# A change to a kernel

A Trainium2 kernel in raw Bass. Each change is traced through the code before it is run; then its result is given, and at the end why.

## The inputs

From the reference program:

~~~python
D_MODEL = 1024
BATCH = 1
SEQ = 256
DEPTH = 2
N_A_LAYERS = (DEPTH + 1) // 2
N_B_LAYERS = DEPTH - N_A_LAYERS
HEAD_DIM = 64
MEM_HEADS = 4
MEM_WIDTH = MEM_HEADS * HEAD_DIM
PRIMARY_WIDTH = D_MODEL - MEM_WIDTH
B_HEADS = PRIMARY_WIDTH // HEAD_DIM
CONV_CH = PRIMARY_WIDTH
CONV_WIDTH = 31
D_FF = 256 * ((8 * D_MODEL // 3 + 255) // 256)
MOBA_BLOCK = 256
MOBA_TOPK = 3
Q_CHUNK = 16
ROPE_THETA = 500000.0
ROPE_DIM = HEAD_DIM // 4
EPS = 1e-6
DEPTH_2 = 1
N_HEADS_A = 4
HEAD_DIM_A = 64
W_A = N_HEADS_A * 2 * HEAD_DIM_A
N_HEADS_B = 4
HEAD_DIM_B = D_MODEL // 8
W_B = N_HEADS_B * HEAD_DIM_B
CONV_W = 4
Q_BLOCK = 128
MLSTM_CHUNK = 64
N_IN = 4 * W_A + 5 * W_B + 2 * N_HEADS_B + 2 * D_MODEL
_drawn_inputs = setup_inputs
def setup_inputs(seed=0):
    out = dict(first_inputs(seed))
    for name, value in second_inputs(seed + 1).items():
        if name != "x":
            out[name + "_2"] = value
    return out
def setup_inputs(seed=0):
    import zlib
    import numpy as np
    out = dict(_drawn_inputs(seed))
    spreads = {}
    factors = {'ffn1_norm_g': 7.608,
     'mix_norm_g': 7.482,
     'mem_norm_g': 8.0,
     'mem_q_norm_g': 8.0,
     'mem_k_norm_g': 8.0,
     'ffn2_norm_g': 8.0,
     'a_ln_g': 48.816,
     'a_ln_b': 41.936,
     'kv_norm_g': 35.354,
     'k_norm_g': 35.449,
     'b_q_norm_g': 40.296,
     'norm_a_2': 197.76,
     'a_dw_bias': 8.0,
     'norm_pre_2': 8.0,
     'norm_post_2': 64.0,
     'b_if_2': 8.0,
     'conv_qk_2': 56.433,
     'lambda_qk_2': 8.0,
     'norm_b_2': 64.0,
     'w_a_2': 2.699,
     'w_b_2': 6.522}
    for name, (base, spread) in spreads.items():
        noise = np.random.default_rng([zlib.crc32(name.encode()), seed]).standard_normal(out[name].shape)
        drawn = base * np.exp(spread * noise) if base else spread * noise
        out[name] = __import__('jax').numpy.asarray(drawn.astype(out[name].dtype))
    for name, factor in factors.items():
        out[name] = (out[name] * factor).astype(out[name].dtype)
    return out
~~~

## The kernel

This version passes the check below. Parts that the changes do not touch are left out, as marked.

~~~python
from contextlib import ExitStack
import concourse.bass as bass
import numpy as np
from concourse import mybir
F32 = mybir.dt.float32
F32R = mybir.dt.float32r
BF16 = mybir.dt.bfloat16
I32 = mybir.dt.int32
ALU = mybir.AluOpType
ACT = mybir.ActivationFunctionType
AX = mybir.AxisListType.X
D = 1024
S = 256
# ... lines 14 to 24 left out
KLIN, QLIN, VLIN, WO1 = 234, 242, 250, 258
# ... lines 26 to 37 left out
def wide(ap, axis, n):
    v = ap.unsqueeze(axis)
    shape = list(v.shape)
    shape[axis] = n
    return v.broadcast_to(shape)
# ... lines 43 to 46 left out
def in_pairs(ap):
    return ap.rearrange("p (a b) -> p a b", a=2)
def in_heads(ap, d=64):
    return ap.rearrange("p (h d) -> p h d", d=d)
# ... lines 51 to 74 left out
    def now(self, event):
        assert self.events[self.n] == event, (self.events[self.n], event)
        self.n += 1
        return self.sem, self.by
    def at(self, event):
        return self.sem, self.value[event]
class Steps:
    def __init__(self, sem):
        self.sem, self.n = sem, 0
    def tick(self):
        self.n += 1
        return self.sem, 1
    def last(self):
# ... lines 88 to 90 left out
def weight_plan():
# ... lines 92 to 114 left out
    wo, wkv, mkv = [("w_o", l) for l in range(2)], ("w_kv", None), [("w_mem_kv", l) for l in range(2)]
# ... lines 116 to 151 left out
def buffers(nc, ctx):
    B = Space()
    def sb(name, shape, dt=F32, c=ctx):
        return c.enter_context(nc.sbuf_tensor(name, shape, dt))
    B.psum = ctx.enter_context(nc.psum_tensor("psum", [128, 8, 512], F32))
    B.bank = [B.psum[:, i, :] for i in range(8)]
    B.raw = sb("raw", [128, RAW, SLOT])
    B.whi = sb("whi", [128, SPLIT, SLOT + BESIDE], F32R)
    B.wlo = sb("wlo", [128, SPLIT, SLOT + BESIDE], F32R)
    B.acc = sb("acc", [128, 512])
    B.sqb = sb("sqb", [128, 2, 512])
    B.rowr = sb("rowr", [128, 2, S])
    B.identb = sb("identb", [128, 128], BF16)
# ... lines 165 to 168 left out
    B.maskb = sb("maskb", [128, 128], BF16)
    B.ident4 = sb("ident4", [128, 32])
    B.mhalf = sb("mhalf", [128, 16])
    x1, r1 = activations(1)
    B.x = [x0, x1]
    B.xh, B.xl = ([x[:, :, e, :] for x in (x0, x1)] for e in range(2))
    B.rh, B.rl = ([x[:, :, e, :] for x in (r0, r1)] for e in range(2))
    B.first = sb("first", [128, 80 + 8 * S])
    B.gcol = B.first[:, 0:80].rearrange("p (k g) -> p k g", k=8)
    B.hT = B.first[:, 80:80 + 8 * S].rearrange("p (k n) -> p k n", k=8)
    B.ident = sb("ident", [128, 128])
    B.ones = sb("ones", [128, 128])
    B.upper = sb("upper", [128, 128])
    B.alib = sb("alib", [128, 2, 4, S], BF16)
    B.hg = sb("hg", [128, 6, 64])
    B.small = sb("small", [128, 320])
    B.kTm = [sb(f"kTm{i}", [128, 2, S]) for i in range(2)]
    B.mkv2 = sb("mkv2", [128, 2, 2, 512])
    B.mkv = [B.mkv2[:, 0], B.mkv2[:, 1]]
    B.htmp = sb("htmp", [128, 2, 512])
# ... lines 189 to 199 left out
    mm = ExitStack()
    B.mem = sb("memt", [128, 8, S], F32, mm)
    B.memr = B.mkv2[:].rearrange("p l t n -> p l (t n)")
# ... lines 203 to 205 left out
    mx = ExitStack()
# ... lines 207 to 219 left out
    A.pbuf = [flat(B.htmp[:]), flat(A.sg[:])]
    A.ptbuf = [flat(A.gr[:]), flat(B.htmp[:])]
    mx.close()
    F1 = ffn_space(1)
    M = B.b = Space()
    kv = ExitStack()
    M.kT = sb("kT", [128, 6, S], F32, kv)
    M.vn = sb("vn", [128, 2, 768], F32, kv)
    M.cs = sb("cs", [128, 2, 2, 8], F32, kv)
    M.posi = sb("posi", [128, 2, 1], I32, kv)
    M.posf = sb("posf", [128, 2], F32, kv)
    M.freq = sb("freq", [128, 8], F32, kv)
    M.ang = sb("ang", [128, 2, 2, 8], F32, kv)
    M.rd = sb("rd", [128, 2, 2, 8], F32, kv)
    sb("even", [128, 20], F32, kv)
    F2 = ffn_space(2)
    mx = ExitStack()
    M.kn = sb("kn", [128, 2, 768], F32, mx)
    M.qn = sb("qn", [128, 2, D], F32, mx)
    M.rtmp = sb("rtmp1", [128, 2, 4, 96], F32, mx)
# ... lines 240 to 246 stand in the diff
    F3 = ffn_space(3)
    B.ffn = [F0, F1, F2, F3]
    T = B.t = Space()
    mx = ExitStack()
# ... lines 251 to 263 left out
    T.pbuf = sb("pb2", [128, 3, 512], F32, mx)
    T.ptbuf = sb("pt2", [128, 2, 256], F32, mx)
# ... lines 266 to 273 left out
def signals(nc, ctx):
    s = Space()
    def sig(name, events, by=1):
        return Signal(ctx.enter_context(nc.semaphore(name)), events, by)
    def steps(name):
        return Steps(ctx.enter_context(nc.semaphore(name)))
    T2 = range(2)
# ... lines 281 to 283 left out
    jobs = [("a", i) for i in range(2)] + [("b", i) for i in range(8)]
# ... lines 285 to 298 left out
    s.consts = sig("consts", ["ones", "ident", "upper", "identb", "mask", "half", "alib", "ident4"])
    s.fills = sig("fills", ["hc", "freq", "qk"])
    s.rstd = sig("rstd", [("n", 0), ("mem", 0), ("mem", 1), ("k0", 0), ("k0", 1), ("n", 1), ("qm", 0),
                          ("qm", 1), "ln", ("n", 2), ("k1", 0), ("k1", 1), ("n", 3), ("n", 4), ("kn", 0), ("kn", 1),
                          ("q", 0), ("q", 1), ("n", 5), ("n", 6), "ya", ("yb", 0), ("yb", 1),
                          ("out", 0), ("out", 1)])
# ... lines 305 to 311 stand in the diff
    s.pe_c = sig("pe_mix_c", ["gt", "F"] + [("xrow", t, j) for t in T2 for j in T2])
    s.zo0 = sig("zo_first_tile", range(3))
    s.att_s = sig("att_scores", jobs + jobs2)
    s.att_t = sig("att_turned", jobs + jobs2)
    s.att_v = sig("att_values", jobs + jobs2)
    s.tail = sig("out_sums", [(t, j) for t in T2 for j in T2])
    s.hi = sig("w_hi", range(SLOTS))
    s.hi0 = sig("first_hi", ["half"])
    gens = [("f0", c) for c in range(8)]
    gens += [(g, c) for g in ("mem0", "mem1") for c in range(8)]
    gens += [("m0", c) for c in range(8)]
    gens += [("o0", t, 0) for t in T2] + [("o0", c) for c in LN_ORDER]
# ... lines 324 to 335 stand in the diff
    s.g_hi = sig("ffn_hi", ffn_pairs)
    s.msq = sig("mem_squares", T2)
    s.a_sig = sig("conv_gate", range(3))
    s.cv_act = sig("conv_pe_out", CONV_PE)
    s.qm = sig("qm_rows", T2)
    s.kv = sig("mem_kv_rows", [(l, t) for l in T2 for t in T2])
    s.kT0 = sig("kT_mem", [(l, t) for l in T2 for t in T2])
    s.qT0 = sig("qT_mem", ["all"])
    s.mem_p = sig("mem_p", jobs[0:2])
# ... lines 345 to 351 left out
    s.rows_act = sig("rows_act", [("kn", 0), ("kn", 1), ("vn", 0), ("vn", 1)])
# ... lines 353 to 380 left out
                               ("q", 0), ("q", 1)])
    s.head = sig("heads", [("k0", 0), ("k0", 1), ("qm", 0), ("qm", 1), ("k1", 0), ("k1", 1), ("kn", 0), ("kn", 1),
                           ("qn", 0), ("qn", 1)])
    s.mx = sig("att_max", jobs + jobs2)
# ... lines 385 to 390 stand in the diff
    s.ln_v = sig("ln_var", ["all"])
    s.ln_mul = sig("ln_mul", LN_ORDER)
    s.ang = sig("rotary_angle", ["all"])
    s.rows_dve = sig("rows_dve", [(g, t) for t in T2 for g in ("q1", "q0")] + [("vn", 0), ("vn", 1)])
# ... lines 395 to 405 left out
    s.dve_step = steps("dve_step")
# ... lines 407 to 411 left out
def tensor_engine(nc, B, s):
    pe = nc.tensor
    bank, psum, rh, rl, ident, ones = B.bank, B.psum, B.rh, B.rl, B.ident, B.ones
    xh, xl = B.xh + B.rh[0:1], B.xl + B.rl[0:1]
    MA, MB, MC = B.a, B.b, B.t
    def mm(o, l, r, start, stop):
        return pe.matmul(o, l, r, start=start, stop=stop, skip_group_check=True)
# ... lines 419 to 423 left out
        for n, (at, b) in enumerate(NORM):
# ... lines 425 to 451 left out
    def part(x, slot, b, ks, start, stop, gen=None):
# ... lines 453 to 479 left out
    def pair(xi, k0, slot, b, ks, start, stop, gen=None):
# ... lines 481 to 493 left out
    def cols(x, K, slot, b, gen=None):
        for i, k0 in enumerate(range(0, K, 4)):
            part(x, slot + i, b, range(k0, min(K, k0 + 4)), k0 == 0, k0 + 4 >= K, gen)
    def first_use(sig, gen, c):
        if gen == "ffn":
            return
        if gen == "o0":
            if c < 6:
                pe.wait_ge(*sig.at((gen, c)))
# ... lines 503 to 510 stand in the diff
        elif gen == "mg":
            if c % 2 == 0:
                pe.wait_ge(*sig.at((gen, c // 2)))
        else:
            pe.wait_ge(*sig.at((gen, c)))
    def rows_steps(x, gen, K, slot, n, banks, tail=0, first=None, free=None):
# ... lines 517 to 544 left out
        for _ in rows_steps(*a, **k):
# ... lines 546 to 550 left out
        for tt in range(2):
# ... lines 552 to 560 left out
    def turn(src, n, gen, tt, ready, banks):
        pe.wait_ge(*ready)
        for i, c in enumerate(range(0, n, 4)):
# ... lines 564 to 566 left out
            t.then_inc(*s.pe_T.now((gen, tt, i)))
# ... lines 568 to 651 left out
        for tt in range(2):
# ... lines 653 to 674 left out
    def mix_a():
# ... lines 676 to 714 left out
        pe.wait_ge(*s.x_lo.at(("o0", 0, 0)))
        pe.wait_ge(*s.ln_sum.at("all"))
        for tt in range(2):
# ... lines 718 to 722 left out
        for _ in gm:
# ... lines 724 to 734 left out
        for tt in range(2):
# ... lines 736 to 740 left out
    def mem_turn(i):
# ... lines 742 to 749 left out
        t.then_inc(*s.att_t.now(("a", i)))
# ... lines 751 to 759 left out
    def pair_scores(i):
        b = 4 * (i % 2)
        if i >= 2:
            pe.wait_ge(*s.exp.at(("b", i - 2)))
        kw = (128 if i < 6 else S, S)
        for tt in (1, 0):
            for h in range(2):
                q = slice(64 * h, 64 * h + 64)
                k = MB.kT[q, i, 0:kw[tt]] if i < 6 else B.kTm[1][q, i - 6, :]
                t = mm(bank[b + h][:, (1 - tt) * S:(1 - tt) * S + kw[tt]], MB.qT[q, i, tt * 128:(tt + 1) * 128], k,
                       tt == 1, i >= 6)
        if i < 6:
            for h in range(2):
                for c in (128, S):
                    t = mm(bank[b + h][:, c:c + 128], B.identb[:], B.maskb[:], False, True)
        t.then_inc(*s.att_s.now(("b", i)))
    def pair_turn(i):
        if i >= 1:
# ... lines 778 to 803 stand in the diff
        pe.wait_ge(*s.h.at((4, 1)))
        rows(X1, None, 8, KLIN, 768, [[2, 3], [6, 7]])
        pe.wait_ge(*s.h.at((4, 3)))
        pe.wait_ge(*s.nv.at(4))
        gq = rows_steps(X0, "q", 8, QLIN, D, [[0, 1], [4, 5]])
        for _ in range(7):
            next(gq)
        for tt in range(2):
            pe.wait_ge(*s.rows_act.at(("kn", tt)))
# ... lines 813 to 818 left out
        for _ in gq:
            pass
        pe.wait_ge(*s.kTb.at((1, 1)))
        gv = rows_steps(X1, None, 8, VLIN, 768, [[2, 3], [6, 7]])
        for tt in range(2):
            for _ in range((3, 1)[tt]):
                next(gv)
            pe.wait_ge(*s.head.at(("qn", tt)))
            pe.wait_ge(*s.hsq.at(("q1", tt)))
            for i in range(2):
                for j in range(4):
                    t = pe.transpose(bank[4 * tt + i][:, j * 128:(j + 1) * 128],
                                     MB.qn[:, tt, (4 * i + j) * 128:(4 * i + j + 1) * 128], ident[:])
                t.then_inc(*s.pe_b.now(("qT", tt, i)))
        next(gv)
        x = B.x[1]
        pe.wait_ge(*s.qTb.at((1, 0)))
# ... lines 836 to 873 stand in the diff
        pe.wait_ge(*s.h.at((6, 3)))
        pe.wait_ge(*s.hi.at(i))
        for k in range(8):
            t = direct(bank[5][:, 0:S], h[:, k, :], l[:, k, :], 2, k, k == 0, k == 7, i if k == 0 else None)
# ... lines 878 to 880 left out
        for tt in range(2):
            t = pe.transpose(bank[5][:, tt * 8:(tt + 1) * 8], MC.oa[0:8, 0, tt * 128:(tt + 1) * 128], ident[0:8, 0:8])
        t.then_inc(*s.pe_c.now("gt"))
    def decay_sums():
# ... lines 885 to 887 left out
        mm(bank[0][:, 4:8], B.upper[:], MC.gates[:, 1, 8:12], False, True).then_inc(*s.pe_c.now("F"))
# ... lines 889 to 906 left out
    def weights_turn2(st, i):
        nk = i // 4 + 1
# ... lines 909 to 913 left out
        t.then_inc(*s.att_t.now((st, i)))
    def values2(st, i, v):
        nk = i // 4 + 1
        if i:
            pe.wait_ge(*s.att.at((st, i - 1)))
# ... lines 919 to 923 left out
    def diff_scores(i):
        tt, h = i // 4, i % 4
        kw = 128 * (tt + 1)
# ... lines 927 to 936 left out
    def mlstm_scores(i):
        tt, h = i // 4, i % 4
        kw = 128 * (tt + 1)
# ... lines 940 to 950 left out
        mm(bank[b][:, 2 * kw - 128:2 * kw], B.identb[:], B.maskb[:], False, True).then_inc(*s.att_s.now(("m", i)))
    def second():
# ... lines 953 to 994 left out
        for _ in range(3):
# ... lines 996 to 1025 left out
        for c in range(4):
# ... lines 1027 to 1030 left out
            elif c == 2:
                pe.wait_ge(*s.att.at(("m", 7)))
# ... lines 1033 to 1036 left out
    def y_turn(g, tt):
        if (g, tt) != ("ya", 0):
            before = {("ya", 1): ("ya", 0, 0), ("yb", 0): ("ya", 1, 0), ("yb", 1): ("yb", 0, 0)}[(g, tt)]
            pe.wait_ge(*s.x_hi.at(before))
            pe.wait_ge(*s.x_lo.at(before))
# ... lines 1042 to 1052 left out
        for tt in range(2):
# ... lines 1054 to 1076 left out
def scalar_engine(nc, B, A, s):
    act = nc.scalar
    bank, psum, xh, rh, hT, gcol, small = B.bank, B.psum, B.xh, B.rh, B.hT, B.gcol, B.small
    MA, MB, MC = B.a, B.b, B.t
    plan = weight_plan()
    splits = [0]
    def split_to(upto):
        while splits[0] <= min(upto, SLOTS - 1):
# ... lines 1085 to 1089 left out
            act.copy(held(hi_slot(B, i), *n), held(B.raw[:, i % RAW, :], *n)).then_inc(*s.hi.now(i))
            splits[0] += 1
    def use(slot, cap=SLOTS):
        side(slot)
        split_to(min(slot + AHEAD, cap))
    def side(slot):
        for n, (at, b) in enumerate(NORM):
# ... lines 1097 to 1125 left out
    def norm_row(n, b):
        act.wait_ge(*s.pe_norm.at((n, "row")))
        act.copy(B.rowr[:, (n + 1) % 2, :], bank[b][:, 128:384]).then_inc(*s.row.now(n))
# ... lines 1129 to 1149 left out
        for gen, gi, x in targets:
# ... lines 1151 to 1155 left out
    def turned(gen, tt, n, x, d0, banks):
        for i, c in enumerate(range(0, n, 4)):
            m = min(4, n - c)
            act.wait_ge(*s.pe_T.at((gen, tt, i)))
# ... lines 1160 to 1162 left out
    def mem_keys_turned(l, tt, b):
        act.wait_ge(*s.pe_a.at(("kT" if l == 0 else "kT1", tt)))
        act.copy(B.kTm[l][:, :, tt * 128:(tt + 1) * 128], bank[b][:, 0:256].rearrange("p (k n) -> p k n", k=2)).then_inc(
            *s.kT0.now((l, tt)))
    def start():
# ... lines 1168 to 1173 left out
        act.copy(h[:, 0:512], B.raw[:, 0, 0:512]).then_inc(*s.hi0.now("half"))
        act.copy(h[:, 512:1024], B.raw[:, 0, 512:1024]).then_inc(*s.hi.now(0))
# ... lines 1176 to 1194 left out
        for tt in range(2):
# ... lines 1196 to 1204 left out
    def ffn(f, targets):
# ... lines 1206 to 1211 left out
        def up_rounded(p):
            act.wait_ge(*s.mul.at((f, p)))
            act.copy(F.gh[:, 2 * p:2 * p + 2, :], in_pairs(F.pr[:, p % 2, :])).then_inc(*s.g_hi.now((f, p)))
# ... lines 1215 to 1245 left out
    def mix_a():
# ... lines 1247 to 1284 left out
        for c in LN_ORDER:
            act.wait_ge(*s.ln_mul.at(c))
            act.activation(MA.cv[:, c, :], MA.cv[:, c, :], ACT.Silu, bias=MA.taps[:, c, 34:35],
                           scale=MA.taps[:, c, 33:34]).then_inc(*s.act_step.tick())
            act.wait_ge(*s.act_step.last())
            act.copy(xh[0][:, c, :], MA.cv[:, c, :]).then_inc(*s.x_hi.now(("o0", c)))
# ... lines 1291 to 1302 left out
        for tt in range(2):
# ... lines 1304 to 1309 left out
    def mem_rows(l, slot, b):
        act.wait_ge(*s.used.at(slot))
        for tt in range(2):
            act.wait_ge(*s.rstd.at(("mem", tt)))
            act.activation(B.mkv[l][:, tt, :], bank[b + tt], ACT.Copy, scale=small[:, 313 + 2 * tt:314 + 2 * tt]).then_inc(
                *s.kv.now((l, tt)))
    def mem_key_squares(l, tt, sq):
        act.wait_ge(*s.kv.at((l, tt)))
        act.activation(in_heads(sq[:, tt, 0:256]), in_heads(B.mkv[l][:, tt, 0:256]), ACT.Square).then_inc(
# ... lines 1319 to 1335 left out
    def mem_turned(i):
        act.wait_ge(*s.att_t.at(("a", i)))
        act.copy(MA.ptbuf[i][:, 0:512], bank[2 * i]).then_inc(*s.pt_act.now(("a", i)))
    def mem_out(i):
        act.wait_ge(*s.att_v.at(("a", i)))
        act.copy(xh[0][:, 6 + i, :], bank[(5, 0)[i]][:, 0:S]).then_inc(*s.x_hi.now(("o0", i, 0)))
    def pair_exp(i):
# ... lines 1343 to 1356 stand in the diff
    def pair_turned(i):
        n = 256 if i < 6 else 512
        act.wait_ge(*s.att_t.at(("b", i)))
# ... lines 1360 to 1369 stand in the diff
        act.wait_ge(*s.used.at(KLIN + 7))
        act.wait_ge(*s.rstd.at(("n", 3)))
        for tt in range(2):
            c = small[:, 2 + tt:3 + tt]
            act.activation(MB.kn[:, tt, 0:512], bank[2 + 4 * tt], ACT.Copy, scale=c)
            act.activation(MB.kn[:, tt, 512:768], bank[3 + 4 * tt][:, 0:256], ACT.Copy, scale=c).then_inc(
                *s.rows_act.now(("kn", tt)))
        use(QLIN)
        for tt in range(2):
            act.wait_ge(*s.rows_act.at(("kn", tt)))
            act.activation(in_heads(MB.sq[:, tt, 0:768]), in_heads(MB.kn[:, tt, :]), ACT.Square).then_inc(
# ... lines 1381 to 1384 left out
        for tt in range(2):
# ... lines 1386 to 1393 left out
        for tt in range(2):
            for e in range(2):
                if e:
                    act.wait_ge(*s.rows_dve.at(("q1", tt)))
# ... lines 1398 to 1402 left out
        use(VLIN + 2)
        for tt, i in ((0, 0), (0, 1), (1, 0)):
            act.wait_ge(*s.pe_b.at(("qT", tt, i)))
            act.copy(MB.qT[:, 4 * i:4 * i + 4, tt * 128:(tt + 1) * 128],
                     bank[4 * tt + i].rearrange("p (k n) -> p k n", k=4)).then_inc(*s.qTb.now((tt, i)))
        for k in (3, 4, 5):
            use(VLIN + k)
# ... lines 1410 to 1431 stand in the diff
            prep(5, p, [("f3", 6, xh[0])])
    def tap0(c):
        act.wait_ge(*s.qk.at(c))
        for b in (2 * c, 2 * c + 1):
# ... lines 1436 to 1452 left out
    def y_squares(k, j):
        act.wait_ge(*s.att.at(("d" if k == "a" else "m", j)))
# ... lines 1455 to 1460 left out
    def pT_copy(st, i):
        nk = i // 4 + 1
        act.wait_ge(*s.att_t.at((st, i)))
        if i >= 2:
            act.wait_ge(*s.att_v.at((st, i - 2)))
        act.copy(MC.ptbuf[:, i % 2, 0:nk * 128], bank[4][:, 0:nk * 128]).then_inc(*s.pt_act.now((st, i)))
# ... lines 1467 to 1472 left out
    def second():
        act.wait_ge(*s.used.at(QK2 - 1))
        act.dma_start(MC.ctap[:], A["short_taps"]).then_inc(*s.ld_ctap.now("all"))
        act.dma_start(MC.ptbuf[:, 0, :], rows128(A["lambda_qk_2"].rearrange("a b d -> (a b d)"))).then_inc(
# ... lines 1477 to 1505 left out
        for i in range(10):
            if i < 8:
                kw = 128 * (i // 4 + 1)
# ... lines 1509 to 1512 left out
                if i >= 3:
                    act.wait_ge(*s.att_t.at(("d", i - 3)))
# ... lines 1515 to 1523 left out
        act.wait_ge(*s.att.at(("d", 7)))
# ... lines 1525 to 1553 left out
        act.wait_ge(*s.y.at(("ya", 1)))
# ... lines 1555 to 1563 left out
        for c in range(4):
            use(WB2 + c)
            act.wait_ge(*s.u.at(("sum", c)))
            act.copy(rh[0][:, 2 * c:2 * c + 2, :], MC.ga[:, 2 * c:2 * c + 2, :]).then_inc(*s.x_hi.now(("mg", c)))
        for k in range(8):
            use(OUT2 + k)
        for tt in range(2):
# ... lines 1571 to 1577 left out
    def gate_fns():
# ... lines 1579 to 1581 left out
        act.activation(e2, e1, ACT.Exp).then_inc(*s.act_step.tick())
        act.wait_ge(*s.act_step.last())
        act.activation(e2, e2, ACT.Ln, bias=1.0).then_inc(*s.c_act.now("ln"))
    def row_back(tt, j, b):
        act.wait_ge(*s.pe_c.at(("xrow", tt, j)))
        act.copy(MC.xrow[tt][:, j * 512:(j + 1) * 512], bank[b]).then_inc(*s.xrow.now((tt, j)))
# ... lines 1588 to 1591 left out
    def mlstm(i):
        kw = 128 * (i // 4 + 1)
# ... lines 1594 to 1597 left out
        if i >= 3:
            act.wait_ge(*s.att_t.at(("m", i - 3)))
        act.activation(p[:, 1, :], bank[i % 3][:, kw:2 * kw], ACT.Exp, bias=nM).then_inc(*s.exp.now(("m", i)))
# ... lines 1601 to 1610 left out
def vector_engine(nc, B, s):
    dve = nc.vector
    bank, psum, xh, xl, rh, rl, hT, gcol, small = B.bank, B.psum, B.xh, B.xl, B.rh, B.rl, B.hT, B.gcol, B.small
    MA, MB, MC = B.a, B.b, B.t
    plan = weight_plan()
    splits = [0]
    def split_to(upto):
        while splits[0] <= min(upto, SLOTS - 1):
# ... lines 1619 to 1621 left out
            dve.tensor_tensor(held(lo_slot(B, i), *n), held(B.raw[:, i % RAW, :], *n),
                              held(hi_slot(B, i), *n).bitcast(F32), ALU.subtract).then_inc(*s.lo.now(i))
            splits[0] += 1
    def use(slot, cap=SLOTS):
        side(slot)
        split_to(min(slot + AHEAD, cap))
    def side(slot):
        for n, (at, b) in enumerate(NORM):
# ... lines 1630 to 1676 left out
        for gen, gi, (h, l) in targets:
# ... lines 1678 to 1801 left out
    def conv_steps():
        for c in CONV_DVE:
            for k in range(31):
# ... lines 1805 to 1809 left out
                else:
                    dve.wait_ge(*s.dve_step.last())
# ... lines 1812 to 1816 left out
                else:
                    t.then_inc(*s.dve_step.tick())
                yield
    def some(steps, n):
        for _ in range(n):
            next(steps, None)
    def mix_a():
        cd = conv_steps()
        row = wide(row_of(1), 1, 2)
        def a_rows(p):
# ... lines 1827 to 1831 left out
            dve.tensor_tensor(in_pairs(B.htmp[:, p % 2, :]), in_pairs(bank[(0, 1, 0)[p]]), row, ALU.mult).then_inc(
                *s.a_a.now(p))
        def gate_rows(p):
# ... lines 1835 to 1837 left out
            dve.tensor_tensor(in_pairs(MA.gr[:, p % 2, :]), in_pairs(bank[(2, 3, 4)[p]]), row, ALU.mult).then_inc(
                *s.a_r.now(p))
        def conv_in(p):
            dve.wait_ge(*s.a_sig.at(p))
            dve.wait_ge(*s.a_a.at(p))
            dve.tensor_tensor(MA.hc[:, 2 * p:2 * p + 2, 30:30 + S], in_pairs(MA.sg[:, p % 2, :]),
                              in_pairs(B.htmp[:, p % 2, :]), ALU.mult).then_inc(*s.hc.now(p))
# ... lines 1845 to 1904 left out
        dve.tensor_tensor(part, MA.cv[:, 3, :], MA.cv[:, 4, :], ALU.add).then_inc(*s.dve_step.tick())
        dve.wait_ge(*s.dve_step.last())
# ... lines 1907 to 1910 left out
        for c in range(6):
# ... lines 1912 to 1915 left out
            dve.tensor_tensor(MA.cv[:, c, :], MA.cv[:, c, :], bank[4][:, 0:S], ALU.subtract).then_inc(*s.ln_sub.now(c))
        dve.wait_ge(*s.ln_sq.at(5))
        dve.tensor_tensor(MA.hc[:, 0:3, 0:S], MA.hc[:, 0:3, 0:S], MA.hc[:, 3:6, 0:S], ALU.add).then_inc(*s.dve_step.tick())
        for c in (1, 2):
            dve.wait_ge(*s.dve_step.last())
# ... lines 1921 to 1928 left out
        for i, c in enumerate(LN_ORDER):
# ... lines 1930 to 1933 left out
            dve.wait_ge(*s.x_hi.at(("o0", c)))
            dve.tensor_tensor(xl[0][:, c, :], MA.cv[:, c, :], xh[0][:, c, :].bitcast(F32), ALU.subtract).then_inc(
# ... lines 1936 to 1942 left out
    def mem_max(i):
# ... lines 1944 to 1947 left out
        dve.wait_ge(*s.dve_step.last())
        dve.tensor_scalar(small[:, c + 4:c + 8], small[:, c:c + 4], -0.125, None, ALU.mult).then_inc(*s.mx.now(("a", i)))
    def mem_weights():
        dve.wait_ge(*s.rsum.at(("a", 1)))
        p = MA.pbuf[1][:, 2 * S:4 * S].rearrange("p (q n) -> p q n", q=2)
        dve.tensor_tensor(p, p, wide(small[:, 190:192], 2, S), ALU.mult).then_inc(*s.mem_pd.now("half"))
    def mem_sums(i):
        c = 160 + 16 * i
        dve.wait_ge(*s.exp.at(("a", i)))
        dve.reciprocal(small[:, c + 12:c + 16], small[:, c + 8:c + 12]).then_inc(*s.rsum.now(("a", i)))
    def mem_turned(i):
        dve.wait_ge(*s.att_t.at(("a", i)))
        dve.tensor_copy(MA.ptbuf[i][:, 512:1024], bank[2 * i + 1]).then_inc(*s.pt_dve.now(("a", i)))
    def mem_out(i):
        dve.wait_ge(*s.x_hi.at(("o0", i, 0)))
        dve.tensor_tensor(xl[0][:, 6 + i, :], bank[(5, 0)[i]][:, 0:S], xh[0][:, 6 + i, :].bitcast(F32), ALU.subtract).then_inc(
            *s.x_lo.now(("o0", i, 0)))
    def rotary():
        dve.wait_ge(*s.ld_pos.at("all"))
        dve.tensor_copy(MB.posf[:], MB.posi[:, :, 0]).then_inc(*s.dve_step.tick())
        dve.wait_ge(*s.fills.at("freq"))
        dve.wait_ge(*s.dve_step.last())
        for tt in range(2):
            t = dve.tensor_scalar(MB.ang[:, tt, 1, :], MB.freq[:], MB.posf[:, tt:tt + 1], None, ALU.mult)
        t.then_inc(*s.dve_step.tick())
# ... lines 1973 to 1978 left out
        dve.wait_ge(*s.dve_step.last())
        dve.tensor_scalar(k1, a1, float(1 / (2 * np.pi)), magic, ALU.mult, ALU.add).then_inc(*s.dve_step.tick())
        dve.wait_ge(*s.dve_step.last())
        dve.tensor_scalar(k1, k1, -magic, None, ALU.add).then_inc(*s.dve_step.tick())
        for c in (c1, c2, c3):
            dve.wait_ge(*s.dve_step.last())
            dve.scalar_tensor_tensor(out=a1, in0=k1, scalar=-c, in1=a1, op0=ALU.mult, op1=ALU.add).then_inc(
                *s.dve_step.tick())
        dve.wait_ge(*s.dve_step.last())
        dve.tensor_scalar(a0, a1, float(np.pi / 2), None, ALU.add).then_inc(*s.dve_step.tick())
        dve.wait_ge(*s.dve_step.last())
        dve.tensor_scalar(k0, a0, float(np.pi), None, ALU.is_gt).then_inc(*s.dve_step.tick())
        dve.wait_ge(*s.dve_step.last())
        dve.scalar_tensor_tensor(out=a0, in0=k0, scalar=-float(2 * np.pi), in1=a0, op0=ALU.mult, op1=ALU.add).then_inc(
            *s.dve_step.tick())
        dve.wait_ge(*s.dve_step.last())
        dve.tensor_scalar(MB.ang[:], MB.ang[:], 3.1415925, -3.1415925, ALU.min, ALU.max).then_inc(*s.ang.now("all"))
    def rope(key, x, tt, nh):
# ... lines 1997 to 2000 left out
        dve.wait_ge(*s.dve_step.last())
        for o, a, b in ((m[0], x1, co), (m[1], x2, si), (m[2], x2, co), (m[3], x1, si)):
            t = dve.tensor_tensor(o, a, b, ALU.mult)
        t.then_inc(*s.dve_step.tick())
        dve.wait_ge(*s.dve_step.last())
        dve.tensor_tensor(x1, m[0], m[1], ALU.subtract)
        dve.tensor_tensor(x2, m[2], m[3], ALU.add).then_inc(*s.head.now(key))
    def pair_max(i):
        b = 4 * (i % 2)
        c = 160 + 16 * (i % 4)
        dve.wait_ge(*s.att_s.at(("b", i)))
        for tt in (1, 0):
            kw = 128 * (tt + 1) if i < 6 else S
            t = dve.reduce_max(small[:, c + 2 * tt:c + 2 * tt + 2], psum[:, b:b + 2, (1 - tt) * S:(1 - tt) * S + kw], AX)
        t.then_inc(*s.dve_step.tick())
        if i == 0:
            dve.wait_ge(*s.rstd.at(("q", 1)))
        r = small[:, 48:176].rearrange("p (t n) -> p t n", t=2)[:, :, 2 * i:2 * i + 2]
# ... lines 2019 to 2045 stand in the diff
            q = slice(256 * e, 256 * (e + 1))
            t = dve.scalar_tensor_tensor(out=in_heads(MB.qn[:, tt, 512 + 256 * e:768 + 256 * e]),
                                         in0=in_heads(bank[4 * tt + 1][:, q]), scalar=r, in1=wide(B.hg[:, 4 + e, :], 1, 4),
                                         op0=ALU.mult, op1=ALU.mult)
        t.then_inc(*s.rows_dve.now(("q1", tt)))
        dve.wait_ge(*s.hsq.at(("q0", tt)))
        dve.scalar_tensor_tensor(out=in_heads(MB.qn[:, tt, 0:512]), in0=in_heads(bank[4 * tt]), scalar=r,
                                 in1=wide(B.hg[:, 4, :], 1, 8), op0=ALU.mult, op1=ALU.mult).then_inc(
# ... lines 2054 to 2056 left out
    def mix_b():
# ... lines 2058 to 2060 left out
        for tt in range(2):
# ... lines 2062 to 2065 left out
        for tt in range(2):
# ... lines 2067 to 2074 left out
        for tt in range(2):
            query_rows(tt)
            dve.wait_ge(*s.rows_dve.at(("q0", tt)))
            rope(("qn", tt), MB.qn[:, tt, 0:768], tt, 12)
            use(VLIN + tt)
        use(VLIN + 2)
        dve.wait_ge(*s.pe_b.at(("qT", 1, 1)))
        dve.tensor_copy(MB.qT[:, 4:8, 128:256], bank[5].rearrange("p (k n) -> p k n", k=4)).then_inc(*s.qTd.now((1, 1)))
        use(VLIN + 3)
        use(VLIN + 4)
# ... lines 2085 to 2112 stand in the diff
            add_h(5, p, WO1 + (2, 3, 5, 7)[p], (0, 2, 6, 4)[p], [("f3", 6, (xh[0], xl[0]))])
    def conv4():
        for c2 in range(0, 8, 2):
            at = {}
            for k in range(1, 4):
                for c in (c2, c2 + 1):
# ... lines 2119 to 2126 left out
                    else:
                        t.then_inc(*s.dve_step.tick())
# ... lines 2129 to 2149 left out
    def diff_max(i):
        kw = 128 * (i // 4 + 1)
# ... lines 2152 to 2154 left out
        dve.tensor_reduce(small[:, c0:c0 + 2], psum[:, b:b + 2, 0:kw], AX, ALU.max, negate=True).then_inc(
            *s.mx.now(("d", i)))
    def diff(i):
        kw = 128 * (i // 4 + 1)
# ... lines 2159 to 2162 left out
        dve.reciprocal(rc, sums).then_inc(*s.dve_step.tick())
        dve.wait_ge(*s.dve_step.last())
        dve.scalar_tensor_tensor(out=r, in0=sums[:, 0:1], scalar=MC.lam[:, 5:6], in1=rc[:, 1:2], op0=ALU.mult,
                                 op1=ALU.mult).then_inc(*s.dve_step.tick())
        dve.wait_ge(*s.dve_step.last())
        dve.scalar_tensor_tensor(out=p[:, 0, :], in0=p[:, 1, :], scalar=r, in1=p[:, 0, :], op0=ALU.mult,
                                 op1=ALU.add).then_inc(*s.p.now(("d", i)))
    def mlstm(i):
        tt, h = i // 4, i % 4
        kw = 128 * (tt + 1)
        b = i % 3
        col = 160 + 12 * (i % 3)
        M, nM, e, den = (small[:, col + q:col + q + 1] for q in range(4))
        p = MC.pbuf[:, i % 3, 0:2 * kw].rearrange("p (c k) -> p c k", c=2)
        dve.wait_ge(*s.att_s.at(("m", i)))
        dve.tensor_reduce(M, bank[b][:, kw:2 * kw], AX, ALU.max, negate=True).then_inc(*s.dve_step.tick())
        dve.wait_ge(*s.dve_step.last())
        dve.tensor_scalar(nM, M, 0.0, None, ALU.min).then_inc(*s.mx.now(("m", i)))
        dve.wait_ge(*s.mx.at(("m", i)))
        dve.tensor_tensor(e, nM, MC.gates[:, tt, 12 + h:13 + h], ALU.subtract).then_inc(*s.floor.now(i))
# ... lines 2183 to 2187 left out
        dve.tensor_reduce(small[:, col + 4:col + 5], small[:, col + 2:col + 4], AX, ALU.max,
                          apply_absolute_value=True).then_inc(*s.dve_step.tick())
        dve.wait_ge(*s.dve_step.last())
        dve.reciprocal(small[:, col + 5:col + 6], small[:, col + 4:col + 5]).then_inc(*s.dve_step.tick())
    def z_gain(i, norm):
# ... lines 2193 to 2195 left out
        dve.tensor_tensor(z, z, wide(MC.nab[:, norm, :], 1, 2), ALU.mult).then_inc(*s.c_dve.now(("zz", i)))
# ... lines 2197 to 2207 left out
    def second():
        cg = conv4()
        row2 = wide(row_of(6), 1, 2)
        def keys(c):
            dve.wait_ge(*s.used.at(QK2 + (2, 3, 5, 7)[c]))
            dve.tensor_tensor(MC.qk[:, 2 * c:2 * c + 2, 3:3 + S], in_pairs(bank[(2, 3, 0, 1)[c]]), row2, ALU.mult).then_inc(
# ... lines 2214 to 2241 left out
        dve.tensor_tensor(l12, l12, MC.lamr[:, 1:4:2, :], ALU.mult).then_inc(*s.dve_step.tick())
        dve.wait_ge(*s.dve_step.last())
# ... lines 2244 to 2247 left out
        for c in range(4):
            for i in range(2):
                use(AQK2 + 2 * c + i)
                some(cg, 2)
                if c == 0 and i == 1:
                    dve.wait_ge(*s.pe_c.at("gt"))
                    dve.tensor_tensor(MC.gt[:], in_pairs(bank[5][:, 0:16]), wide(MC.bif[:], 1, 2), ALU.add).then_inc(
# ... lines 2255 to 2258 left out
            if c == 2:
                dve.wait_ge(*s.c_act.at("ln"))
                dve.scalar_tensor_tensor(out=lf, in0=fg, scalar=0.0, in1=e2, op0=ALU.min, op1=ALU.subtract).then_inc(
# ... lines 2262 to 2264 left out
        dve.tensor_tensor(MC.lam[:, 4:5], MC.lam[:, 3:4], MC.lam[:, 2:3], ALU.subtract).then_inc(*s.dve_step.tick())
        dve.wait_ge(*s.dve_step.last())
# ... lines 2267 to 2275 left out
        dve.tensor_copy(Fc, in_pairs(bank[0][:, 0:8])).then_inc(*s.c_dve.now("F"))
        dve.wait_ge(*s.c_dve.at("F"))
        dve.tensor_tensor(w, MC.gt[:, :, 0:4], Fc, ALU.subtract).then_inc(*s.c_dve.now("w"))
# ... lines 2279 to 2285 left out
        for i in range(10):
# ... lines 2287 to 2289 left out
            if 0 <= j < 8:
                c0 = 160 + 12 * (j % 3)
                dve.wait_ge(*s.att_v.at(("d", j)))
                dve.tensor_scalar(MC.oa[:, j // 4, (j % 4) * 128:(j % 4 + 1) * 128], bank[5][:, 0:128],
                                  small[:, c0 + 6:c0 + 7], None, ALU.mult).then_inc(*s.att.now(("d", j)))
# ... lines 2295 to 2297 left out
        for _ in range(3):
# ... lines 2299 to 2334 left out
        for c in range(4):
# ... lines 2336 to 2343 left out
            dve.wait_ge(*s.x_hi.at(("mg", c)))
            dve.tensor_tensor(rl[0][:, 2 * c:2 * c + 2, :], in_pairs(ga), rh[0][:, 2 * c:2 * c + 2, :].bitcast(F32),
                              ALU.subtract).then_inc(
# ... lines 2347 to 2352 left out
        for tt in range(2):
# ... lines 2354 to 2372 left out
def gpsimd_engine(nc, B, s):
    pool = nc.gpsimd
    MA, MB, MC, small = B.a, B.b, B.t, B.small
    def step(t):
        t.then_inc(*s.pool_step.tick())
        pool.wait_ge(*s.pool_step.last())
    def constants():
        pool.memset(B.ones[:], 1.0).then_inc(*s.consts.now("ones"))
        step(pool.memset(B.ident[:], 0.0))
        pool.affine_select(out=B.ident[:], in_=B.ident[:], compare_op=ALU.not_equal, fill=1.0, base=0,
                           pattern=[[-1, 128]], channel_multiplier=1).then_inc(*s.consts.now("ident"))
# ... lines 2384 to 2386 left out
        pool.wait_ge(*s.consts.at("ident"))
        pool.tensor_copy(B.identb[:], B.ident[:]).then_inc(*s.consts.now("identb"))
# ... lines 2389 to 2394 left out
        for tt in range(2):
# ... lines 2396 to 2425 left out
    for tt in range(2):
        pool.wait_ge(*s.msq.at(tt))
        rstd(("mem", tt), small[:, 312 + 2 * tt:313 + 2 * tt], small[:, 313 + 2 * tt:314 + 2 * tt], D, 1)
    for tt in range(2):
# ... lines 2430 to 2437 left out
    for tt in range(2):
# ... lines 2439 to 2442 left out
    for tt in range(2):
# ... lines 2444 to 2450 left out
    for tt in range(2):
        heads(("kn", tt), 12, 32 + 64 * tt)
    for tt in range(2):
        ss, r = small[:, 32 + 64 * tt:48 + 64 * tt], small[:, 48 + 64 * tt:64 + 64 * tt]
# ... lines 2455 to 2460 stand in the diff
    norm(6)
    g2 = (1.0 - LAM_INIT) ** 2
    pool.wait_ge(*s.ysq.at(("a", 7)))
    step(pool.tensor_scalar(small[:, 208:216], small[:, 200:208], 1.0 / (128 * g2), EPS / g2, ALU.mult, ALU.add))
    pool.tensor_tensor(small[:, 208:216], small[:, 208:216], B.mhalf[:, 0:8], ALU.pow).then_inc(*s.rstd.now("ya"))
    for tt in range(2):
        pool.wait_ge(*s.ysq.at(("b", 4 * tt + 3)))
        rstd(("yb", tt), small[:, 216 + 4 * tt:220 + 4 * tt], small[:, 224 + 4 * tt:228 + 4 * tt], 128, 4)
    for tt in range(2):
# ... lines 2470 to 2475 left out
def sync_engine(nc, B, A, s):
    sp = nc.sync
    MA = B.a
    def conv_loads():
        sp.wait_ge(*s.x_lo.at(("mem1", 7)))
# ... lines 2481 to 2498 left out
    for j, (_, _, nk, _, n) in enumerate(weight_plan()):
# ... lines 2500 to 2509 left out
    for tt in range(2):
# ... lines 2511 to 2517 left out
        B = buffers(nc, ctx)
        B.out = out
        B.conv_mem = nc.dram_tensor("conv_mem", (3, 2, 128, 32 + S), F32, kind="Internal").ap()
# ... lines 2521 to 2541 left out
    for i, ((name, l), k0, nk, c0, n) in enumerate(weight_plan()):
# ... lines 2543 to 2565 left out
~~~

## The check

Each version is built for the chip and then run in the instruction-level simulator with its race detector on. The run must end, and the outputs must be finite and agree with the reference within bounds. A version can fail by a data race, a semaphore race, a deadlock, NaN or inf, wrong values, a read of memory that it has not written, or a refusal by the build. The simulator fills memory that was never written with NaN and refuses most reads of bytes that still belong to an earlier tile.

## Change 1, to the kernel above

~~~diff
--- before.py
+++ after.py
@@ -240,7 +240,9 @@
     M.qT = sb("qT", [128, 8, S], F32, mx)
     M.att = sb("att1", [128, 2, D], F32, mx)
     M.sq = M.att
-    M.pbuf = [M.qn[:, 0, :], M.qn[:, 1, :], sb("pb1", [128, D], F32, mx)]
+    M.pbuf = [M.qn[:, 0, :], M.qn[:, 1, :], sb("pb1", [128, D], F32, mx), M.att[:, 0, :]]
+    M.rwide = M.rtmp[:].rearrange("p t a b -> p (t a b)").rearrange("p (b n) -> p b n", n=S)
+    M.obuf = M.att[:, 1, :].rearrange("p (b n) -> p b n", b=4)
     M.ptbuf = [flat(M.kn[:])[:, 0:D], sb("pt1", [128, D], F32, mx)]
     mx.close()
     kv.close()
@@ -305,7 +307,7 @@
     s.pool_step = steps("pool_step")
     s.used = sig("slot_used", range(OUT2 + 4))
     s.pe_norm = sig("pe_norm", [(n, w) for n in range(7) for w in ("stat", "row") if w == "stat" or n in NORM_ROWS])
-    s.pe_T = sig("pe_T", [("o1", t, i) for i in T2 for t in T2] + [(g, t, 0) for g in ("ya", "yb") for t in T2])
+    s.pe_T = sig("pe_T", [(g, t, 0) for g in ("ya", "yb") for t in T2])
     s.pe_a = sig("pe_mix_a", [("kT", 0), ("kT", 1), "qT", "mean", "var", "row", ("kT1", 0), ("kT1", 1)])
     s.pe_conv = sig("pe_conv", CONV_PE)
     s.pe_b = sig("pe_mix_b", [("kT", t, i) for t in T2 for i in T2] + [("qT", t, i) for t in T2 for i in T2])
@@ -324,12 +326,13 @@
     gens += [("f1", c) for c in range(8)]
     gens += [(g, 2 * p + j) for p in P4 for g in ("kv", "f2") for j in T2]
     gens += [("q", c) for c in range(8)]
-    gens += [("o1", t, i) for i in T2 for t in T2]
     gens += [(g, c) for g in ("f3", "w2") for c in range(8)]
     gens += [(g, t, 0) for g in ("ya", "yb") for t in T2]
     gens += [("mg", c) for c in range(4)]
     s.x_hi = sig("x_hi", gens)
     s.x_lo = sig("x_lo", gens)
+    s.recip_wide = sig("att_recip_wide", range(8))
+    s.o_hi, s.o_lo = sig("att_hi", range(8)), sig("att_lo", range(8))
     s.row = sig("norm_row", NORM_ROWS)
     s.sq = sig("squares", h_pairs)
     s.silu = sig("ffn_silu", ffn_pairs)
@@ -385,6 +388,8 @@
     s.pt_dve = sig("att_pT_dve", jobs)
     s.p = sig("att_p", jobs2)
     s.rsum = sig("mem_sums", jobs[0:2])
+    s.recip_row = sig("att_recip_row", range(8))
+    s.recip = sig("att_recip", jobs[2:])
     s.att = sig("att_out", jobs[2:] + jobs2)
     s.ln_sub = sig("ln_sub", range(6))
     s.ln_sum = sig("ln_sum", ["all"])
@@ -503,8 +508,7 @@
             elif c == 6:
                 pe.wait_ge(*sig.at((gen, 1, 0)))
         elif gen == "o1":
-            if c % 4 == 0:
-                pe.wait_ge(*sig.at((gen, 1, c // 4)))
+            pe.wait_ge(*(s.o_hi if sig is s.x_hi else s.o_lo).at(c))
         elif gen in ("ya", "yb"):
             if c % 4 == 0:
                 pe.wait_ge(*sig.at((gen, 1, 0)))
@@ -778,26 +782,30 @@
             pe.wait_ge(*s.pt_dve.at(("b", i - 1)))
             pe.wait_ge(*s.pt_act.at(("b", i - 1)))
         pe.wait_ge(*s.exp.at(("b", i)))
-        for j in range(6 if i < 6 else 8):
-            t = pe.transpose(bank[2 + 4 * (j // 4)][:, j % 4 * 128:(j % 4 + 1) * 128],
-                             MB.pbuf[i % 3][:, j * 128:(j + 1) * 128], ident[:])
+        for d, j in enumerate((4, 0, 1, 5, 2, 3) if i < 6 else (4, 0, 5, 1, 6, 2, 7, 3)):
+            pe.transpose(bank[2 + 4 * (d // 4)][:, d % 4 * 128:(d % 4 + 1) * 128],
+                         MB.pbuf[i % 4][:, j * 128:(j + 1) * 128], ident[:])
+        pe.wait_ge(*s.recip_wide.at(i))
+        if i >= 2:
+            pe.wait_ge(*s.att.at(("b", i - 2)))
+        for tt in range(2):
+            t = pe.transpose(bank[3 + 4 * (i % 2)][:, 256 + tt * 128:384 + tt * 128],
+                             MB.rwide[:, i % 3, tt * 128:(tt + 1) * 128], ident[:])
         t.then_inc(*s.att_t.now(("b", i)))
     def pair_values(i):
-        if i >= 2:
-            pe.wait_ge(*s.att.at(("b", i - 2)))
         pe.wait_ge(*s.pt_dve.at(("b", i)))
         pe.wait_ge(*s.pt_act.at(("b", i)))
-        for tt in (1, 0):
-            nk = tt + 1 if i < 6 else 2
+        pe.wait_ge(*s.recip_row.at(i))
+        n = 384 if i < 6 else 512
+        for k in range(2):
+            q0 = 128 if k and i < 6 else 0
             for h in range(2):
-                for k in range(nk):
-                    if i < 6:
-                        v = MB.vn[:, k, (2 * i + h) * 64:(2 * i + h + 1) * 64]
-                    else:
-                        v = B.mkv[1][:, k, 256 + (2 * i - 12 + h) * 64:256 + (2 * i - 11 + h) * 64]
-                    j = 4 * (1 - tt) + h * nk + k
-                    t = mm(bank[3 + 4 * (i % 2)][:, tt * 128 + h * 64:tt * 128 + (h + 1) * 64],
-                           MB.ptbuf[i % 2][:, j * 128:(j + 1) * 128], v, k == 0, k == nk - 1)
+                if i < 6:
+                    v = MB.vn[:, k, (2 * i + h) * 64:(2 * i + h + 1) * 64]
+                else:
+                    v = B.mkv[1][:, k, 256 + (2 * i - 12 + h) * 64:256 + (2 * i - 11 + h) * 64]
+                t = mm(bank[3 + 4 * (i % 2)][64 * h:64 * h + 64, q0:S], v,
+                       MB.ptbuf[i % 2][:, h * n + k * S:h * n + k * S + S - q0], k == 0, k == 1)
         t.then_inc(*s.att_v.now(("b", i)))
     def mix_b():
         X0, X1 = (rh[0], rl[0]), (rh[1], rl[1])
@@ -836,38 +844,28 @@
         pair_scores(0)
         pe.wait_ge(*s.qTd.at((1, 1)))
         pair_scores(1)
+        for _ in range(2):
+            next(gv)
+        pair_scores(2)
         for _ in gv:
             pass
-        for i in range(2, 12):
-            if i in (4, 6):
-                if i == 4:
-                    pe.wait_ge(*s.rows_dve.at(("vn", 1)))
-                pair_values(i - 4)
-            if i < 8:
-                pair_scores(i)
-            if i == 2:
-                pe.wait_ge(*s.rows_act.at(("vn", 1)))
-            if i >= 4 and i not in (4, 6):
-                pair_values(i - 4)
-            if i < 10:
-                pair_turn(i - 2)
-            if i == 9:
-                for tt in range(2):
-                    att_turn(tt, 0, tt, 3)
+        pair_scores(3)
+        pe.wait_ge(*s.rows_act.at(("vn", 1)))
+        pe.wait_ge(*s.rows_dve.at(("vn", 1)))
+        for i in range(8):
+            pair_turn(i)
+            if i < 4:
+                pair_scores(i + 4)
+            if i != 3:
+                pair_values(i if i < 3 else i - 1)
         pair(1, 0, WO1, 0, range(4), True, False, "o1")
-        for tt in range(2):
-            att_turn(tt, 1, 4 + tt, 7)
+        pair_values(7)
         pair(1, 0, WO1 + 1, 2, range(4), True, False)
         pair(1, 0, WO1 + 2, 0, range(4, 8), False, True, "o1")
         pair(1, 0, WO1 + 3, 2, range(4, 8), False, True)
         for c, b in ((4, 6), (6, 4)):
             for e in range(2):
                 pair(1, 0, WO1 + c + e, b, range(4 * e, 4 * e + 4), e == 0, e == 1)
-    def att_turn(tt, i, b, last):
-        pe.wait_ge(*s.att.at(("b", last)))
-        for c in range(4 * i, 4 * i + 4):
-            t = pe.transpose(bank[b][:, c % 4 * 128:(c % 4 + 1) * 128], MB.att[:, tt, c * 128:(c + 1) * 128], ident[:])
-        t.then_inc(*s.pe_T.now(("o1", tt, i)))
     def gate_cols():
         i = GATE2
         h, l = weights(i, 8, 128)
@@ -1343,14 +1341,14 @@
         b = 4 * (i % 2)
         c = 160 + 16 * (i % 4)
         act.wait_ge(*s.mx.at(("b", i)))
-        if i >= 3:
-            act.wait_ge(*s.att_t.at(("b", i - 3)))
+        if i >= 4:
+            act.wait_ge(*s.att_t.at(("b", i - 4)))
         for tt in (1, 0):
             kw = 128 * (tt + 1) if i < 6 else S
             for h in range(2):
                 q = 2 * tt + h
                 r = 48 + 64 * tt + 2 * i + h
-                t = act.activation(MB.pbuf[i % 3][:, 512 * (1 - tt) + h * kw:512 * (1 - tt) + (h + 1) * kw],
+                t = act.activation(MB.pbuf[i % 4][:, 512 * (1 - tt) + h * kw:512 * (1 - tt) + (h + 1) * kw],
                                    bank[b + h][:, (1 - tt) * S:(1 - tt) * S + kw], ACT.Exp, bias=small[:, c + 4 + q:c + 5 + q],
                                    scale=small[:, r:r + 1], accum_out=small[:, c + 8 + q:c + 9 + q])
         t.then_inc(*s.exp.now(("b", i)))
@@ -1360,10 +1358,6 @@
         if i >= 2:
             act.wait_ge(*s.att_v.at(("b", i - 2)))
         act.copy(MB.ptbuf[i % 2][:, 512:512 + n], bank[6][:, 0:n]).then_inc(*s.pt_act.now(("b", i)))
-    def att_turned(tt, i, b):
-        act.wait_ge(*s.pe_T.at(("o1", tt, i)))
-        act.copy(xh[1][:, 4 * i:4 * i + 4, tt * 128:(tt + 1) * 128],
-                 bank[b].rearrange("p (k n) -> p k n", k=4)).then_inc(*s.x_hi.now(("o1", tt, i)))
     def mix_b():
         for i in range(8):
             use(KLIN + i)
@@ -1410,22 +1404,19 @@
         pair_exp(0)
         pair_exp(1)
         use(VLIN + 6)
+        pair_exp(2)
         act.wait_ge(*s.used.at(VLIN + 7))
         for tt in range(2):
             act.activation(MB.vn[:, tt, 0:512], bank[2 + 4 * tt], ACT.Copy, scale=small[:, 2 + tt:3 + tt]).then_inc(
                 *s.rows_act.now(("vn", tt)))
-        for i in range(2, 10):
-            pair_turned(i - 2)
-            if i == 4:
+        for i in range(8):
+            pair_turned(i)
+            if i < 5:
+                pair_exp(i + 3)
+            elif i == 5:
                 use(VLIN + 7)
-            if i < 8:
-                pair_exp(i)
-        for tt in range(2):
-            att_turned(tt, 0, tt)
-        use(WO1)
-        for tt in range(2):
-            att_turned(tt, 1, 4 + tt)
-        use(WO1 + 1)
+        for i in range(2):
+            use(WO1 + i)
         for p in range(4):
             for i in range((1, 1, 2, 2)[p]):
                 use(WO1 + (2, 3, 4, 6)[p] + i)
@@ -2019,27 +2010,26 @@
         dve.wait_ge(*s.dve_step.last())
         dve.scalar_tensor_tensor(out=in_pairs(small[:, c + 4:c + 8]), in0=in_pairs(small[:, c:c + 4]), scalar=-1.0, in1=r,
                                  op0=ALU.mult, op1=ALU.mult).then_inc(*s.mx.now(("b", i)))
-    def pair_turned(i):
+    def pair_recip(i):
         c = 160 + 16 * (i % 4)
         dve.wait_ge(*s.exp.at(("b", i)))
         if i >= 4:
-            dve.wait_ge(*s.att.at(("b", i - 4)))
-        dve.reciprocal(small[:, c + 12:c + 16], small[:, c + 8:c + 12]).then_inc(*s.dve_step.tick())
+            dve.wait_ge(*s.recip_wide.at(i - 4))
+        dve.reciprocal(small[:, c + 12:c + 16], small[:, c + 8:c + 12]).then_inc(*s.recip.now(("b", i)))
+    def pair_turned(i):
         dve.wait_ge(*s.att_t.at(("b", i)))
         if i >= 2:
             dve.wait_ge(*s.att_v.at(("b", i - 2)))
         dve.tensor_copy(MB.ptbuf[i % 2][:, 0:512], bank[2]).then_inc(*s.pt_dve.now(("b", i)))
+        if i >= 4:
+            dve.wait_ge(*s.o_lo.at(i - 4))
+        dve.tensor_copy(MB.obuf[:, i % 4, :], bank[3 + 4 * (i % 2)][:, S:2 * S]).then_inc(*s.recip_row.now(i))
     def pair_out(i):
-        c = 160 + 16 * (i % 4)
+        b = bank[3 + 4 * (i % 2)]
         dve.wait_ge(*s.att_v.at(("b", i)))
-        dve.tensor_tensor(MB.att[:, :, i * 128:(i + 1) * 128].rearrange("p t (h d) -> p t h d", h=2),
-                          bank[3 + 4 * (i % 2)][:, 0:256].rearrange("p (t h d) -> p t h d", t=2, h=2),
-                          wide(in_pairs(small[:, c + 12:c + 16]), 3, 64), ALU.mult).then_inc(*s.att.now(("b", i)))
-    def att_turned(tt, i, b):
-        o = (slice(None), slice(4 * i, 4 * i + 4), slice(tt * 128, (tt + 1) * 128))
-        dve.wait_ge(*s.x_hi.at(("o1", tt, i)))
-        dve.tensor_tensor(xl[1][o], bank[b].rearrange("p (k n) -> p k n", k=4), xh[1][o].bitcast(F32),
-                          ALU.subtract).then_inc(*s.x_lo.now(("o1", tt, i)))
+        dve.wait_ge(*s.recip_row.at(i))
+        o = MB.obuf[:, i % 4, :]
+        dve.tensor_tensor(o, b[:, 0:S], o, ALU.mult).then_inc(*s.att.now(("b", i)))
     def query_rows(tt):
         r = small[:, 6 + tt:7 + tt]
         for e in range(2):
@@ -2085,28 +2075,27 @@
         pair_max(0)
         pair_max(1)
         use(VLIN + 5)
+        pair_recip(0)
+        pair_recip(1)
+        pair_max(2)
         dve.wait_ge(*s.used.at(VLIN + 7))
         for tt in range(2):
             dve.tensor_scalar(MB.vn[:, tt, 512:768], bank[3 + 4 * tt][:, 0:256], small[:, 2 + tt:3 + tt], None,
                               ALU.mult).then_inc(*s.rows_dve.now(("vn", tt)))
-        for i in range(2, 10):
-            if i < 8:
-                pair_max(i)
-            if i == 3:
-                use(VLIN + 6)
-            if i == 6:
-                use(VLIN + 7)
-            pair_turned(i - 2)
-            if i >= 4:
-                pair_out(i - 4)
-        for tt in range(2):
-            att_turned(tt, 0, tt)
-        pair_out(6)
+        pair_max(3)
+        for i in range(8):
+            pair_turned(i)
+            if i < 4:
+                pair_max(i + 4)
+            if i:
+                pair_out(i - 1)
+            if i < 6:
+                pair_recip(i + 2)
+            if i in (3, 5):
+                use(VLIN + 6 + (i - 3) // 2)
         pair_out(7)
-        use(WO1)
-        for tt in range(2):
-            att_turned(tt, 1, 4 + tt)
-        use(WO1 + 1)
+        for i in range(2):
+            use(WO1 + i)
         for p in range(4):
             for i in range((1, 1, 2, 2)[p]):
                 use(WO1 + (2, 3, 4, 6)[p] + i)
@@ -2455,6 +2444,22 @@
         pool.wait_ge(*s.ssum.at(("q", tt)))
         step(pool.tensor_scalar(r, ss, 64 * EPS, None, ALU.add))
         pool.tensor_tensor(r, r, B.mhalf[:, 0:16], ALU.pow).then_inc(*s.rstd.now(("q", tt)))
+    def recip_wide(i):
+        pool.wait_ge(*s.recip.at(("b", i)))
+        if i >= 3:
+            pool.wait_ge(*s.att_t.at(("b", i - 3)))
+        c = 172 + 16 * (i % 4)
+        pool.tensor_copy(in_heads(MB.rwide[:, i % 3, :]), wide(small[:, c:c + 4], 2, 64)).then_inc(*s.recip_wide.now(i))
+    recip_wide(0)
+    recip_wide(1)
+    for i in range(8):
+        if i < 6:
+            recip_wide(i + 2)
+        o, h = MB.obuf[:, i % 4, :], B.xh[1][:, i, :]
+        pool.wait_ge(*s.att.at(("b", i)))
+        pool.tensor_copy(h, o).then_inc(*s.o_hi.now(i))
+        pool.wait_ge(*s.o_hi.at(i))
+        pool.tensor_tensor(B.xl[1][:, i, :], o, h.bitcast(F32), ALU.subtract).then_inc(*s.o_lo.now(i))
     norm(5)
     pool.wait_ge(*s.used.at(QK2 - 1))
     pool.memset(MC.qk[:, :, 0:3], 0.0).then_inc(*s.fills.now("qk"))
~~~

### Trace

1. Hunks in order.
- Buffers: `pbuf` gets a fourth slot, `att[:, 0, :]`. `rwide` is `rtmp` seen as [128, 3, 256]. `obuf` is `att[:, 1, :]` seen as [128, 4, 256].
- Signals: the `("o1", t, i)` events leave `pe_T`, `x_hi` and `x_lo`. `recip_wide`, `o_hi`, `o_lo`, `recip_row` and `recip` are new.
- PE: `first_use` waits per chunk for "o1". `pair_turn` reorders its transposes and adds two of `rwide` into bank 3 or 7, columns 256:512. `pair_values` now produces a [head dim, query] output. The `mix_b` order changes and `att_turn` goes.
- ACT: `pbuf` goes modulo 4, `att_turned` goes, exps are issued three ahead.
- DVE: `pair_recip` is split out, `pair_turned` copies the reciprocal row, `pair_out` multiplies into `obuf`.
- Pool: `recip_wide` and the hi/lo split into `xh[1]`, `xl[1]`.

2. Is the transpose order right? For i < 6, `512 * (1 - tt) + h * kw` makes blocks 0..3 = tt1 (h0k0, h0k1, h1k0, h1k1), 4 = tt0 h0k0 and 5 = tt0 h1k0. Order (4,0,1,5,2,3) gives h0: k0 tt0, k0 tt1, k1 tt1, then the same for h1. With n = 384, h0 k0 reads 0:256 and k1 reads 256:384 into columns 128:256. h1 reads 384:640 and 640:768. For i ≥ 6, (4,0,5,1,6,2,7,3) with n = 512 gives h0 k0 at 0:256, k1 at 256:512, h1 at 512:1024. Both match, and the ACT copy length (256 or 512) covers columns from 512 up.

3. Shapes of the values matmul: `v` is [128 keys, 64], the moving operand is [128, 256] or [128, 128], and the output is partitions 64h..64h+63. Start partitions 0 and 64 are legal column tiles. Could one head's start clear the other's bits? The Trainium skill's PSUM page puts the clear at bank × written quadrants; h0 owns quadrants 0-1 and h1 owns 2-3. The k = 1 matmul has start false and lands on columns that k = 0 wrote, so it accumulates. The rows at columns 256:512 lose bits only, and `pe.wait_ge(*s.recip_row.at(i))` has them copied already.

4. Reciprocal layout. `small` column c+12+q has q = 2tt+h, and `in_heads(MB.rwide[:, i % 3, :])` spreads it to column 128tt+64h+d. Transposed, partition 64h+d holds query 128tt+r at bank column 256+128tt+r. The values are at partition 64h+d, query column 128tt+r, so `b[:, 0:S]` times `o` pairs correctly. Pool's 172+16(i%4) equals 160+16(i%4)+12. The result is channel 64h+d of pair i, which is chunk i of `xh[1]`, as the old transpose of columns 128i gave.

5. Reuse of the small buffers.
- `rwide` slot i%3: Pool waits `att_t(i-3)`, which the last `rwide` transpose increments.
- Before the first use, rope's reads of `rtmp` precede `head(("qn",1))`, which precedes the qT transposes, scores 0, exp 0 and recip 0.
- `small` c+12: `pair_recip(i)` waits `recip_wide(i-4)`.
- c+8: exp 4 waits `mx(4)`, issued on DVE after `pair_turned(0)`, whose `att_t(0)` followed `recip_wide(0)`, hence recip 0. Exp 7 likewise follows turned 3.
- c..c+8: max 4 to max 7 come after recip 0 to recip 3, which waited on the exps.

6. `pbuf[3]` and `obuf` alias `sq`. Are square sums still reading? Their reader feeds `ssum(("q",1))`, then `rstd`, and `pair_max(0)` waits `rstd(("q",1))` before `mx(0)`. Exp 3 and `recip_row(0)` are later. Exp 7 rewrites `att[:,0]` after `att_t(3)`. `obuf` slot 0 at i = 4 waits `o_lo(0)`, and Pool issued that after waiting `o_hi(0)`, so both reads are over. `att[:,0]` and `att[:,1]` are disjoint.

7. PSUM banks.
- Bank 3/7: `pair_turn(i)` waits `att(i-2)` ahead of the new transposes; for i = 0 and 1 the earlier readers are DVE's vn copies, closed by `rows_dve` at ("vn", 1).
- Bank 2/6: the waits on `pt_dve(i-1)` and `pt_act(i-1)` remain.
- During `recip_row(4)` on bank 3, PE runs scores on banks 0/1 or 4/5, or values(3) on bank 7.
- `out(3)` on bank 7 waits `att_v(3)`, and turn 5 waits `att(3)`.
- Output projection: bank 0 follows exp 6 (waited by turn 6). Bank 2 and bank 6 follow values 7, which waited both pt signals. Bank 4 follows exp 7. No engine pair is left unordered on a bank.

8. Does the early `pair_scores(2)` stall? The next calls on `gv` total 3+1+1+2 = 7 over slots 250..257; whether it yields at least seven times rests on unprinted lines, though `range(7)` on the equally long `gq` suggests it. Scores 2 needs exp 0, which ACT issues before `use(VLIN + 6)`. DVE has passed `use(VLIN + 5)` before max 2, as it did before waiting for `used(VLIN+7)`. ACT's exp 2 needs mx 2, which needs att_s 2 and, by queue order, recip 1 and so exp 1. The chain has no return edge.

9. Loop by hand.
- i = 0: PE turn 0 (exp 0, recip_wide 0), scores 4 (exp 2), values 0 (recip_row 0). DVE: max 3, turned 0, max 4, recip 2. ACT: turned 0, exp 3.
- i = 1: turn 1, scores 5 (exp 3, issued by ACT in trip 0), values 1. DVE: turned 1, max 5, out 0, recip 3.
- i = 3: turn 3 needs recip_wide 3, which Pool issues after att 0; scores 7 needs exp 5 (ACT trip 2, mx 5 from DVE trip 1). No values.
- i = 4: turn 4 needs recip_wide 4 (recip 4 from DVE trip 2, Pool after att 1) and att 2, from out 2 in DVE trip 3 after values 2. Then values 3, so out 3 proceeds.
- i = 5: DVE turned 5 needs att_v 3, already issued; recip 7 needs exp 7 from ACT trip 4.
- i = 7: recip_wide 7 follows att 4; turn 7 needs att 5 from DVE trip 6; then values 6.

10. Tail. `pair(1, 0, WO1, 0, range(4), ...)` runs before values 7 and needs `o_hi`/`o_lo` 0..3, which need only att 3. Its weights come at the latest from `use(VLIN + 7)` in trip 5 on both engines; AHEAD is unprinted, but at least 1 is implied, since the old `pair` at WO1+1 followed work gated on `use(WO1)`. Values 7 needs turned 7 on both engines, none of which wait on WO1. Chunks 4..7 get their waits at WO1+2. The identity test `sig is s.x_hi` depends on unprinted callers of `first_use`, whose form matches the other branches.

11. Removed waits. `pe_T("o1")` and the whole-half `x_hi`/`x_lo` waits go. The per-chunk waits cover every element that PE reads. Earlier PE readers of `x[1]` are issued before values 0, whose `att_v` precedes Pool's first write. Later users of the overlaid space follow `o_lo(7)` through the projection, so Pool's reads of `obuf` are done. `now` sequences match the event lists 0..7 for all five new signals.

12. Operand rules. Pool touches `small`, `rwide`, `obuf`, `xh[1]`, `xl[1]`, all SBUF, so its ban from PSUM is kept. `pair_out` has one PSUM input. Pool now writes the rounded hi part that ACT wrote before; the Trainium skill does not say how GpSimd rounds to float32r. The lo part subtracts the stored hi, so it follows whatever was stored.

13. Weighing. No fault follows from the printed lines. The riskiest new access is the `rwide` transpose into bank 3/7 beside the previous pair's output, closed by `pe.wait_ge(*s.att.at(("b", i - 2)))`. The remaining risks are the float32r write by Pool and the unprinted helpers. The forecast is a pass.

Verdict before the run: it passes the check (chance of passing: 83 in 100).

### Result

The version passed the check. It also gave the right result on a Trainium2 chip.

## Why change 1 passed

A near version failed with a data race:

~~~text
PsumBankConflict: PSUM bank conflict (core 0): PE WRITE(psum) and the earlier DVE READ(psum) both use PSUM bank 3, partitions 0-31, and nothing orders them: the earlier instruction is DVE instruction #645 and engine PE is only synchronized with DVE instructions through #644.
Prior Instruction I-14238 : DVE TensorCopy out=[dt.float32@att1_set+1024:[[2048, 128], [1, 256]]] in=[dt.float32@psum_set+1792:[[4096, 128], [1, 256]]]  update:S[att_recip_row]++1
[cut]
~~~

From that version to this one:

~~~diff
--- before.py
+++ after.py
@@ -796,4 +796,5 @@
         pe.wait_ge(*s.pt_dve.at(("b", i)))
         pe.wait_ge(*s.pt_act.at(("b", i)))
+        pe.wait_ge(*s.recip_row.at(i))
         n = 384 if i < 6 else 512
         for k in range(2):
~~~

The easiest place to break is bank 3 or 7, which now holds two things. `pair_turn` transposes `rwide` into columns 256:512 and DVE copies them to `obuf`. `pair_values` then writes columns 0:256 of the same bank. The columns differ, but the Trainium skill's PSUM page says that two engines collide by bank and 32-partition quadrant, disjoint columns included. So the copy must finish before the first values matmul.

The line that ensures this is `pe.wait_ge(*s.recip_row.at(i))` in `pair_values`. The near version lacks only that line. Its `pt_dve` wait covers the DVE copy of `bank[2]`, which is issued just before the `obuf` copy.

The message fits: PE is synchronized through #644 (likely the `pt_dve` copy), while the reader is #645, a TensorCopy that increments `att_recip_row`. Source offset 1792 is 3·512 + 256, and destination offset 1024 is `obuf` slot 0, so i is 0 or 4, likely 0. The PE write is likely `pair_values` of that i, with h = 0 on partitions 0-31.

The opposite order, the next `rwide` transposes against `pair_out`, is held by `pe.wait_ge(*s.att.at(("b", i - 2)))`. The deciding rule comes from the message and the PSUM page. The chip result was also right.

The trace in hindsight. The forecast was right. Step 3 quoted the deciding wait, though for cleared bits rather than the bank conflict; step 7 never named the pair of values matmul and `obuf` copy.

Step 7, "PE runs scores on banks 0/1 or 4/5", is false for `recip_row(4)`: the last scores, 7, precede turn 4, so the possible PE work includes turn 5's transposes into bank 2.

Step 10 gives a wrong reason for "at least 1 is implied": old `use(WO1)` could serve the old `pair` at WO1 itself. The bound itself holds, because both versions of DVE wait for `s.used.at(VLIN + 7)` when the last call was `use(VLIN + 5)`, so its splits must run at least two slots ahead.

Step 11, "event lists 0..7 for all five", is false: four use 0..7, and `recip` uses `jobs[2:]`.

Steps 8 and 10 rested on left-out lines (the yields, callers of `first_use`). The pass settles those and Pool's hi/lo split within the check.

To carry over. When a change puts a second operand into another column range of a PSUM bank, check that the later writer's waits cover the very instruction that reads that range, since a wait on the same engine's preceding instruction does not cover it.
